# A change to a kernel

A Trainium2 kernel in raw Bass. Each change is traced through the code before it is run; then its result is given, and at the end why.

## The inputs

From the reference program:

~~~python
D_MODEL = 2048
BATCH = 1
SEQ = 256
DEPTH = 2
N_META = 16
GRID_W = 64
EPS = 1e-6
NA_HEADS = 8
NA_DIM = 128
NA_WIDTH = NA_HEADS * NA_DIM
WIN_H = 8
WIN_W = 16
NA_QB = 16
NA_KSPAN = NA_QB + WIN_W
ML_HEADS = 4
ML_QK = 128
ML_V = 256
ML_QK_WIDTH = ML_HEADS * ML_QK
ML_WIDTH = ML_HEADS * ML_V
ML_CHUNK = 64
MIX_WIDTH = NA_WIDTH + ML_WIDTH
EVEN_SIZES = (NA_WIDTH, NA_WIDTH, NA_WIDTH, ML_QK_WIDTH, ML_QK_WIDTH, ML_WIDTH, ML_WIDTH, 4 * ML_HEADS)
EVEN_IN = 3 * NA_WIDTH + 2 * ML_QK_WIDTH + 2 * ML_WIDTH + 4 * ML_HEADS
GLA_HEADS = 4
GLA_DK = 256
GLA_DV = 512
GLA_KW = GLA_HEADS * GLA_DK
GLA_VW = GLA_HEADS * GLA_DV
GLA_RANK = 16
GLA_TAU = 16.0
GLA_CHUNK = 64
ODD_SIZES = (GLA_KW, GLA_KW, GLA_VW, GLA_VW, GLA_RANK, GLA_RANK)
ODD_IN = 2 * GLA_KW + 2 * GLA_VW + 2 * GLA_RANK
D_FF = 5632
CONV_W = 3
N_EVEN = (DEPTH + 1) // 2
N_ODD = DEPTH // 2
kernel_name = 'hybrid_natten_mlstm_gla_encoder'
_drawn_inputs = setup_inputs
def setup_inputs(seed: int = 0) -> dict:
    key = jax.random.key(seed)
    ks = jax.random.split(key, 24)
    nrm = lambda kk, shape, scale: jax.random.normal(kk, shape, jnp.float32) * scale
    gain = lambda kk, shape: 1.0 + nrm(kk, shape, 0.02)
    f_bias = jnp.linspace(3.0, 6.0, ML_HEADS, dtype=jnp.float32)
    zeros_h = jnp.zeros((ML_HEADS,), jnp.float32)
    gate_offset = jnp.concatenate([zeros_h, f_bias, zeros_h, f_bias])
    return {
        'x': nrm(ks[0], (BATCH, SEQ, D_MODEL), 1.0),
        'meta_tokens': nrm(ks[1], (N_META, D_MODEL), 1.0),
        'norm_mix': gain(ks[2], (DEPTH, D_MODEL)),
        'norm_ffn': gain(ks[3], (DEPTH, D_MODEL)),
        'ab_w_in': nrm(ks[4], (N_EVEN, D_MODEL, EVEN_IN), D_MODEL ** -0.5),
        'ab_gate_bias': nrm(ks[5], (N_EVEN, 4 * ML_HEADS), 0.01) + gate_offset,
        'ab_q_gain': gain(ks[6], (N_EVEN, NA_DIM)),
        'ab_k_gain': gain(ks[7], (N_EVEN, NA_DIM)),
        'ab_rel_bias': nrm(ks[8], (N_EVEN, NA_HEADS, 2 * WIN_H - 1, 2 * WIN_W - 1), 0.02),
        'ab_ml_gain': gain(ks[9], (N_EVEN, ML_WIDTH)),
        'ab_w_out': nrm(ks[10], (N_EVEN, MIX_WIDTH, D_MODEL), MIX_WIDTH ** -0.5),
        'c_w_in': nrm(ks[11], (N_ODD, D_MODEL, ODD_IN), D_MODEL ** -0.5),
        'c_gate_up': nrm(ks[12], (N_ODD, 2, GLA_RANK, GLA_KW), GLA_RANK ** -0.5),
        'c_gate_bias': nrm(ks[13], (N_ODD, 2, GLA_KW), 0.1),
        'c_head_gain': gain(ks[14], (N_ODD, GLA_VW)),
        'c_w_out': nrm(ks[15], (N_ODD, GLA_VW, D_MODEL), GLA_VW ** -0.5),
        'ffn_w_up': nrm(ks[16], (DEPTH, D_MODEL, 2 * D_FF), D_MODEL ** -0.5),
        'ffn_conv_w': nrm(ks[17], (DEPTH, CONV_W, 2 * D_FF), CONV_W ** -0.5),
        'ffn_conv_b': nrm(ks[18], (DEPTH, 2 * D_FF), 0.01),
        'ffn_w_down': nrm(ks[19], (DEPTH, D_FF, D_MODEL), D_FF ** -0.5),
    }
def setup_inputs(seed=0):
    import zlib
    import numpy as np
    out = dict(_drawn_inputs(seed))
    spreads = {}
    factors = {'ab_q_gain': 8.0,
     'ab_k_gain': 8.0,
     'ab_rel_bias': 49.058,
     'ab_ml_gain': 5.2,
     'c_gate_bias': 2.868,
     'c_head_gain': 19.691,
     'ffn_conv_b': 5.145,
     'norm_ffn': 4.345}
    for name, (base, spread) in spreads.items():
        noise = np.random.default_rng([zlib.crc32(name.encode()), seed]).standard_normal(out[name].shape)
        drawn = base * np.exp(spread * noise) if base else spread * noise
        out[name] = __import__('jax').numpy.asarray(drawn.astype(out[name].dtype))
    for name, factor in factors.items():
        out[name] = (out[name] * factor).astype(out[name].dtype)
    return out
~~~

## The kernel

This version passes the check below. Parts that the changes do not touch are left out, as marked.

~~~python
import numpy as np
import concourse.bass as bass
from concourse import mybir
from contextlib import ExitStack
F32 = mybir.dt.float32
F32R = mybir.dt.float32r
BF16 = mybir.dt.bfloat16
U16 = mybir.dt.uint16
ALU = mybir.AluOpType
ACT = mybir.ActivationFunctionType
AX = mybir.AxisListType
P = 128
D = 2048
# ... lines 14 to 19 stand in the diff
NA_HEADS, ML_HEADS, GLA_HEADS = 8, 4, 4
NA_UNITS = 2 * NA_HEADS
NA_SCALE = 128 ** -0.5
ML_SCALE = 128 ** -0.5
GLA_SCALE = 256 ** -0.5
# ... lines 25 to 34 left out
LEVELS = [("in", H) for H in (1, 2, 4, 8, 16, 32, 64)] + [("edge", META), ("edge", META + P)]
# ... lines 36 to 48 left out
def build(nc, x, meta_tokens, norm_mix, norm_ffn, ab_w_in, ab_gate_bias, ab_q_gain, ab_k_gain,
# ... lines 50 to 53 left out
    def add(name, w, ks, iters, evac, row0=0, col0=0, x0=0, t0=0, **kw):
        ng = 8 // len(ks)
        gemms.append(dict(name=name, w=w, row0=row0, ks=ks, ng=ng, gs=len(ks), iters=iters, col0=col0, evac=evac,
                          x0=x0, t0=t0, it0=state["it"], gr0=state["gr"], **kw))
        state["it"] += iters
        state["gr"] += iters * ng
    full, half = [4, 4, 4, 4], [4, 4]
# ... lines 61 to 64 left out
    def ffn(layer, ready, up_t0, down_t0):
        f0 = 0
        for part, nt in enumerate(PARTS):
            add(f"up{layer}{part}", ffn_w_up[layer], full, nt // 2, "conv", col0=f0 * P, t0=up_t0,
                layer=layer, f0=f0, ready=ready)
            add(f"down{layer}{part}", ffn_w_down[layer], full if nt == 16 else [4, 4, 3, 3], 4, "resid",
# ... lines 71 to 81 stand in the diff
        g["c0"] = conv_it
        if g["evac"] == "conv":
            conv_it += g["iters"]
    for g, before in zip(gemms[1:], gemms):
# ... lines 86 to 90 left out
    with ctx:
        place = {"at": 16512}
        def sb(name, shape, dt=F32, at=None):
            size = int(np.prod(shape[1:])) * (2 if dt in (BF16, U16) else 4)
            if at is None:
                at = place["at"]
                place["at"] = (at + size + 31) // 32 * 32
            assert at + size <= 229344, (name, at, size)
            return nc.alloc_sbuf_tensor_at(name, shape, dt, offset=at)
        h = sb("h", [P, KT, T])
        act_hi = sb("act_hi", [P, KT, T], F32R)
        act_lo = sb("act_lo", [P, KT, T], F32R)
# ... lines 103 to 106 left out
        ones = sb("ones", [P, P])
        vec = sb("vec", [P, V_N])
        conv = sb("conv", [P, 2, 4, 2 * FT])
# ... lines 110 to 116 stand in the diff
        TB = T * 4
        proj = sb("proj", [P, 48, T], at=zone)
        v_tok = sb("v_tok", [P, 3, D], at=zone + 48 * TB)
        M = zone + 48 * TB + 3 * D * 4
# ... lines 121 to 131 left out
        e_rr = sb("e_rr", [P, T], at=M + 16 * TB)
# ... lines 133 to 137 left out
        y_ml = sb("y_ml", [P, 8, T], at=zone + 32 * TB)
        q_rev = sb("q_rev", [P, NA_HEADS, T], at=zone + 24 * TB)
        sq2 = sb("sq2", [P, 2, T], at=M + 2 * TB)
        rt2 = sb("rt2", [P, 2, T], at=M + 4 * TB)
# ... lines 142 to 144 left out
        bias = sb("bias", [P, 4, T], at=zone + 44 * TB)
# ... lines 146 to 150 left out
        bc = sb("bc", [P, 2, 8, T], at=zone + 16 * TB)
# ... lines 152 to 155 left out
        at_t = sb("at_t", [P, 2, 2, T], at=M + 8 * TB)
        at_m = sb("at_m", [META, 2, T], at=M + 12 * TB)
# ... lines 158 to 169 left out
        ps = ctx.enter_context(nc.psum_tensor("ps", [P, 8, 512], F32))
        pm = [ps[:, 4 + b, :] for b in range(4)]
        names = {}
        def S(name):
            if name not in names:
                names[name] = ctx.enter_context(nc.semaphore(name))
            return names[name]
        landed = [S(f"weights_landed{j}") for j in range(4)]
        all_sems = """const_done tok_in0 tok_in1 tok_in2 tok_in3 param_in conv_in tail_in gup_in hi_done split_done used bank_free u_ready conv_mid gates_done
            silu_done mid_done mid_split act_chain dve_chain pool_chain xT_done h_built par_done par_evac
            sq_ready sq_added ss_ready rt_ready rs_ready x_hi act_ready n_ready tail_scaled tail_done tail_evac
            vt_done vt_copied vg_stored qk_sq qk_ss qk_rt qk_ready bias_in0 bias_in1 bias_in2 bias_in3 bias_ready
# ... lines 182 to 188 stand in the diff
            S(n)
        def bcast(ap, n, at=1):
            dims = [list(v) for v in ap.ap]
            dims.insert(at, [0, n])
            return bass.AP(ap.tensor, ap.offset, dims)
        def strided(ap, dims):
            return bass.AP(ap.tensor, ap.offset, [list(ap.ap[0])] + dims)
        units = []
        for hd in range(GLA_HEADS):
# ... lines 198 to 201 left out
        def level_span(l):
            kind, H = LEVELS[l]
# ... lines 204 to 230 left out
        def o_tile(n):
            hd, e = n // 4, n % 4
            return proj[:, (2 * hd + e) if e < 2 else (8 + 2 * hd + e - 2), :]
# ... lines 234 to 238 left out
        for k in range(4):
# ... lines 240 to 261 stand in the diff
        def cb(hd, d):
# ... lines 263 to 271 left out
        def _(sp):
            def fetch(g, i, s, wait=True):
                n = g["w"].shape[1]
                grp, c = s // g["gs"], s % g["gs"]
# ... lines 276 to 381 left out
        def _(act):
# ... lines 383 to 422 left out
            def gemm(g, first=None, beside=None, last_beside=None):
                def body(i, nxt, ni, side=None, late=False):
                    for s in range(8):
                        if side:
                            advance(side)
                        if s + 3 < 8:
                            hi(g, i, s + 3)
                        elif nxt:
                            hi(nxt, ni, s + 3 - 8)
                        if late:
                            if s >= 6:
                                evac(g, i, s - 6)
                        elif s % g["gs"] == g["gs"] - 1:
                            evac(g, i, s // g["gs"])
                last, start = g["iters"] - 1, 0
                if first:
                    body(0, g, 1, first, late=True)
                    finish(first)
                    start = 1
                if beside:
                    for i in range(start, last):
                        body(i, g, i + 1, beside)
                else:
                    with act.Fori(start, last) as i:
                        body(i, g, i + 1)
                body(last, g["next"], 0, beside or last_beside)
# ... lines 449 to 460 left out
            def norm(n):
                g = G[NORM_BEFORE[n]]
                act.wait_ge(S("used"), 8 * (g["it0"] + g["iters"]))
                for k in range(NORM_EARLY[n], KT):
                    norm_high(n, k)
            def norm_side(n):
                for q in range(4):
                    A(sq[:, 4 * q:4 * q + 4, :], h[:, 4 * q:4 * q + 4, :], ACT.Square).then_inc(S("sq_ready"), 1)
# ... lines 469 to 475 stand in the diff
                    act.wait_ge(S("par_done"), 2)
                    flat = conv[:, :, :, :].rearrange("p a b c -> p (a b c)")
                    A(flat[:, 0:440], pm[2][:, 0:440], ACT.Copy)
                    A(flat[:, 440:704], pm[3][:, 0:264], ACT.Copy).then_inc(S("par_evac"), 1)
                    yield
            def vt_copy(n, b):
                act.wait_ge(S("vt_done"), n + 1)
# ... lines 483 to 495 left out
            def even():
                M_ = ML_HEADS
                for t in range(EVEN_TICKS):
# ... lines 499 to 536 left out
                    if hd is not None:
# ... lines 538 to 540 left out
                        if hd:
                            act.wait_ge(S("po_ss"), hd)
                        A(e_sq[:, :, :], y_ml[:, 2 * hd:2 * hd + 2, :], ACT.Square).then_inc(S("po_sq"), 1)
                        act.wait_ge(S("bank_free"), 2 + G["na_in"]["gr0"])
                        o_ = proj[:, 40 + 2 * hd:42 + 2 * hd, :]
                        A(o_, o_, ACT.Sigmoid).then_inc(S("po_gate"), 1)
                    hd = at_tick(t, MIX0 + 10, PER_HEAD, M_)
                    if hd is not None:
# ... lines 549 to 566 stand in the diff
                        load_bias(n)
                    if t == META0 + 1:
                        act.wait_ge(S("nm_max"), 1)
                        A(na_m[:, :, :], na_m[:, :, :], ACT.Exp).then_inc(S("nm_exp"), 1)
                    if t == META0 + 2:
                        act.wait_ge(S("nm_ptdone"), 1)
                        A(na_mt[:, :, :], pm[3][0:META, P:2 * P], ACT.Copy).then_inc(S("nm_ptcopied"), 1)
                        act.wait_ge(S("nm_ptcopied"), 1)
                    n = at_tick(t, NA0 + 1, 1, NA_UNITS)
                    if n is not None:
                        act.wait_ge(S("na_max"), n + 1)
                        A(na_p[:, n % 2, :], na_s[:, n % 2, :], ACT.Exp, bias=col[:, n % 2:n % 2 + 1],
# ... lines 579 to 585 stand in the diff
                        act.wait_ge(S("na_ptdone"), n + 1)
                        if hd >= 2:
                            act.wait_ge(S("na_pv"), hd - 1)
                        if qt == 0:
                            A(pt_m[:, hd % 2, 0:META], na_mt[:, hd, :], ACT.Copy)
# ... lines 591 to 597 stand in the diff
                            act.wait_ge(S("act_ready"), 24 + hd - 3)
                        A(ntmp[:, hd % 4, :], pm[3][:, 0:T], ACT.Copy).then_inc(S("na_stored"), 1)
                        act.wait_ge(S("na_stored"), hd + 1)
                        A(act_hi[:, 8 + hd, :], ntmp[:, hd % 4, :], ACT.Copy).then_inc(S("x_hi"), 1)
                    yield
            act.wait_ge(S("par_done"), 1)
            A(vec[:, :], pm[0][:, 0:V_N], ACT.Copy).then_inc(S("par_evac"), 1)
            act.wait_ge(S("const_done"), 3)
            act.wait_ge(S("par_evac"), 1)
            for k in range(0, KT, 2):
# ... lines 608 to 611 left out
                if k % 4 == 2 and k < 12:
                    s = k // 4
                    act.wait_ge(landed[s], 16)
                    A(w_hi[:, s, :], raw[:, s, :], ACT.Copy).then_inc(S("hi_done"), 1)
                if k == 2:
                    load_more()
# ... lines 618 to 627 stand in the diff
            def ffn_stage(layer, n):
# ... lines 629 to 637 left out
            def gates_side():
                yield from norm_side(2)
                yield
                act.wait_ge(S("gup_in"), 1)
                for j in range(2):
                    act.dma_start(gup[RANK * j:RANK * (j + 1), j, :], c_gate_up[0, j]).then_inc(S("gup_in"), 16)
                yield
            def decays():
                for q in range(8):
# ... lines 647 to 658 left out
                    chain.link(A(ge[:, :, :], ge[:, :, :], ACT.Exp, scale=-1.0))
# ... lines 660 to 666 stand in the diff
                            t0, t1 = level_span(units[level_units[v]][2])
# ... lines 668 to 670 left out
                            A(e, e, ACT.Exp, scale=1.0 / GLA_TAU).then_inc(S("gl_exp"), 1)
                    if t % 4 == 1 and 5 <= t <= 33:
                        for m in range(2):
                            vt_copy(16 + (t - 5) // 2 + m, 2 + m)
# ... lines 675 to 712 stand in the diff
            high(15)
            gemm(G["gl_out1"], last_beside=norm_early(3))
# ... lines 715 to 728 left out
        def _(dve):
            chain = Chain(dve, S("dve_chain"))
# ... lines 731 to 737 stand in the diff
                dve.wait_ge(S("hi_done"), (it + g["it0"]) * 8 + (s + 1))
                V.tensor_tensor(w_lo[:, s % 4, 0:kc * 256], raw[:, s % 4, 0:kc * 256],
                                w_hi[:, s % 4, 0:kc * 256].bitcast(F32), ALU.subtract).then_inc(S("split_done"), 1)
            def evac(g, i, grp):
                n = i + g["it0"]
                pair = grp % 2
                t0 = g["t0"]
                banks = ps[:, 2 * pair:2 * pair + 2, 0:T - t0]
                dve.wait_ge(S("used"), n * 8 + g["gs"] * (grp + 1))
                if g["evac"] == "resid":
                    hh = h[:, bass.ds(i * (2 * g["ng"]) + 2 * grp, 2), t0:T]
# ... lines 749 to 762 stand in the diff
                o0 = META if t0 else 0
                b1 = max(o0, 1)
                V.tensor_tensor(un[:, grp, :, t0:T], banks, rs, ALU.mult).then_inc(S("u_ready"), 1)
                dve.wait_ge(S("u_ready"), c * 2 + (grp + 1))
                dve.sem_inc(S("bank_free"), 1)
                dve.wait_ge(S("conv_mid"), c * 2 + (grp + 1))
# ... lines 769 to 833 left out
            def norm_side(n):
                for t in range(5):
                    if t == 1 and n in (0, 2):
                        o, w = (0, GATES) if n == 0 else (GATES, LRS)
                        dve.wait_ge(S("tail_in"), 48)
                        V.tensor_tensor(tail_w[:, :, o:o + w], tail_w[:, :, o:o + w],
                                        bcast(vec[:, NORM_V[n]:NORM_V[n] + KT], w, 2), ALU.mult).then_inc(S("tail_scaled"), 1)
                    yield
                dve.wait_ge(S("rt_ready"), n + 1)
                V.reciprocal(rstd[:, :], rstd[:, :]).then_inc(S("rs_ready"), 1)
                dve.wait_ge(S("rs_ready"), n + 1)
                yield
                if n in (0, 2):
                    w = GATES if n == 0 else LRS
                    dve.wait_ge(S("tail_done"), n // 2 + 1)
                    ins = V.tensor_tensor(tail[0:w, :], pm[1][0:w, 0:T], rstd[0:w, :], ALU.mult)
                    if n == 0:
                        link(ins)
                        ins = V.tensor_scalar(tail[0:w, :], tail[0:w, :], gate_b[:, :], None, ALU.add)
                    ins.then_inc(S("tail_evac"), 1)
                    yield
# ... lines 855 to 918 left out
                V.tensor_reduce(col[:, n % 2:n % 2 + 1], na_s[:, n % 2, :], AX.X, ALU.max, negate=True).then_inc(S("na_max"), 1)
# ... lines 920 to 923 left out
                V.tensor_scalar(na_p[:, n % 2, :], na_p[:, n % 2, :], c, None, ALU.mult).then_inc(S("na_norm"), 1)
# ... lines 925 to 928 left out
            def even():
                one = bass.AP(ones, 0, [[P, ML_HEADS], [0, T]])
                for t in range(EVEN_TICKS):
# ... lines 932 to 953 left out
                    if hd is not None:
                        dve.wait_ge(S("po_rt"), hd + 1)
                        link(V.reciprocal(e_rr[:, :], e_rr[:, :]))
                        for k in (2 * hd, 2 * hd + 1):
                            link(V.scalar_tensor_tensor(y_ml[:, k, :], y_ml[:, k, :], vec[:, V_ML + k:V_ML + k + 1], e_rr[:, :],
# ... lines 959 to 965 stand in the diff
                        meta_queries()
                    n = at_tick(t, NA0 + 1, 1, NA_UNITS)
# ... lines 968 to 974 stand in the diff
            def decays():
                onesT = bass.AP(ones, 0, [[P, P], [0, T]])
                for q in range(8):
# ... lines 978 to 983 left out
                    for m in range(2):
                        v = turn(bc[:, :, k + m, :], j)
                        ins = V.tensor_tensor_scan(v, onesT, v, 0.0, ALU.mult, ALU.add)
                    ins.then_inc(S("b_done"), 1)
# ... lines 988 to 998 stand in the diff
                    if v >= 2:
# ... lines 1000 to 1002 left out
                    V.tensor_tensor(o, b, r, ALU.subtract).then_inc(S("gl_dsub"), 1)
# ... lines 1004 to 1009 left out
                def take(u):
# ... lines 1011 to 1015 left out
                    diag = strided(at_t[:, s, 0, META:META + P], [[T + P, 2], [1, P]])
                    if d is None:
                        if hd >= 2:
                            dve.wait_ge(S("gl_pv"), 4 * (hd - 1))
                        V.scalar_tensor_tensor(at_m[:, s, 0:META], b[0:META, 2 * P:2 * P + META], 2.0, ident[0:META, 0:META],
                                               ALU.mult, ALU.mult)
                        ins = V.scalar_tensor_tensor(diag, strided(b, [[P, 2], [1, P]]), 2.0, bcast(ident[:, :], 2),
                                                     ALU.mult, ALU.mult)
                        ins.then_inc(S("gl_cp"), 1)
# ... lines 1025 to 1034 stand in the diff
                        else:
                            ins = V.tensor_copy(at_t[:, s, 0, 0:META], b[:, 0:META])
# ... lines 1037 to 1042 left out
                for t in range(GL_TICKS):
# ... lines 1044 to 1053 left out
                    for k in LOW.get(t, ()):
                        low_gla(k)
# ... lines 1056 to 1071 stand in the diff
                norm_low(0, k)
                if k % 4 == 3 and k < 12:
                    lo(gemms[0], 0, k // 4)
# ... lines 1075 to 1084 stand in the diff
            def ffn_stage(layer, n):
# ... lines 1086 to 1091 left out
            ffn_stage(0, 1)
# ... lines 1093 to 1104 stand in the diff
                low_gla(k)
# ... lines 1106 to 1109 left out
        def _(pe):
            mm = nc.tensor.matmul
            tr = nc.tensor.transpose
            def gemm(g, first=None, beside=None, last_beside=None):
                mid = g.get("mid")
                xh, xl = (g_hi, g_lo) if mid else (act_hi, act_lo)
                t0 = g["t0"]
# ... lines 1117 to 1155 left out
            def norm_side(n):
                for t in range(4):
                    yield
                pe.wait_ge(S("sq_added"), 3 * n + 3)
                for k in range(4):
                    ins = mm(pm[0][:, 0:T], ones[:, :], sq[:, k, :], start=(k == 0), stop=(k == 3))
                ins.then_inc(S("ss_ready"), 1)
                yield
                if n in (0, 2):
                    o, w = (0, GATES) if n == 0 else (GATES, LRS)
                    pe.wait_ge(S("tail_scaled"), n // 2 + 1)
                    for k in range(KT):
                        ins = mm(pm[1][0:w, 0:T], tail_w[:, k, o:o + w], h[:, k, :], start=(k == 0), stop=(k == KT - 1))
                    ins.then_inc(S("tail_done"), 1)
                    yield
                if n == 0:
                    pe.wait_ge(S("conv_in"), 16 * 8)
                    for j in range(8):
                        b = pm[2] if j < 5 else pm[3]
                        ins = tr(b[:, 88 * (j % 5):88 * (j % 5 + 1)], stage[0:88, j, :], ident[0:88, 0:88])
                    ins.then_inc(S("par_done"), 1)
                    yield
# ... lines 1178 to 1181 left out
            def weigh(o, v0, ptt, ptm):
                mm(o, v_tok[0:META, 0, v0:v0 + P], ptm, start=True, stop=False)
                mm(o, v_tok[:, 1, v0:v0 + P], ptt[:, 0, :], start=False, stop=False)
                return mm(o, v_tok[:, 2, v0:v0 + P], ptt[:, 1, :], start=False, stop=True)
            def even():
                gr = G["na_in"]["gr0"]
                for t in range(EVEN_TICKS):
# ... lines 1189 to 1233 left out
                    if u is not None:
# ... lines 1235 to 1241 left out
                        tr(b[:, P:P + tn], ml_sum[0:tn, META + P:T], ident[0:tn, 0:tn]).then_inc(S("ml_ptdone"), 1)
                    hd = at_tick(t, MIX0 + 9, PER_HEAD, ML_HEADS)
                    if hd is not None:
                        pe.wait_ge(S("po_sq"), hd + 1)
# ... lines 1246 to 1252 stand in the diff
                            pe.wait_ge(S("qk_rt"), k)
                        else:
                            pe.wait_ge(S("ml_ptcopied"), 3 * ML_HEADS)
# ... lines 1256 to 1258 left out
                    for n, b in EVEN_VT.get(t, ()):
# ... lines 1260 to 1267 left out
                        elif n < 10:
                            pe.wait_ge(S("po_rt"), ML_HEADS)
# ... lines 1270 to 1276 stand in the diff
                        for hd in range(NA_HEADS):
# ... lines 1278 to 1285 left out
                    if n is not None:
                        hd, qt = n // 2, n % 2
                        t0 = TILES[1 + qt][0]
                        if n < 2:
                            pe.wait_ge(S("vt_copied"), 12)
# ... lines 1291 to 1297 stand in the diff
                            pe.wait_ge(S("na_ptcopied"), n)
                        b = pm[2]
# ... lines 1300 to 1306 stand in the diff
                            pe.wait_ge(S("nm_ptcopied"), 1)
                        else:
                            pe.wait_ge(S("na_stored"), hd)
                        pe.wait_ge(S("vt_copied"), sum(len(v) for q, v in EVEN_VT.items() if q < t))
                        weigh(pm[3][:, 0:T], hd * P, pt[:, hd % 2], pt_m[:, hd % 2, :]).then_inc(S("na_pv"), 1)
                    yield
            def decays():
                pe.wait_ge(S("tail_evac"), 2)
                pe.wait_ge(S("gup_in"), 33)
                for q in range(8):
# ... lines 1317 to 1321 left out
                    ins.then_inc(S("gu_mm"), 1)
# ... lines 1323 to 1341 stand in the diff
                            vt(n + m, ntmp[:, (n + m) % 4, :], 2 + m)
                    if t in WEIGH:
# ... lines 1344 to 1347 left out
                        if n >= 2:
# ... lines 1349 to 1355 stand in the diff
            def squares(hd):
# ... lines 1357 to 1363 stand in the diff
                b = pm[u % 2]
                if u >= 2:
                    pe.wait_ge(S("gl_cp"), u - 1)
                if d is None:
                    L, R = proj[:, 8 + 2 * hd:10 + 2 * hd, :], proj[:, 2 * hd:2 * hd + 2, :]
                    kind, H = "in", 1
                else:
                    v = levels_before[u]
                    pe.wait_ge(S("gl_dmul"), v + 1)
# ... lines 1373 to 1383 stand in the diff
                    gram(b[0:META, 0:P], 0, META, META + P, P, L, R)
# ... lines 1385 to 1388 left out
            pe.wait_ge(S("const_done"), 3)
# ... lines 1390 to 1410 left out
                gemm(G[f"up{layer}2"])
# ... lines 1412 to 1421 stand in the diff
            ffn_stage(1, 3)
            def ending():
                for t in range(8 * 4 + 6):
                    for b in range(2):
                        q = at_tick(t, 8 + 1 + 2 * b, 8, 4)
                        if q is not None:
                            n, t0 = 2 * q + b, TILES[1 + b][0]
# ... lines 1429 to 1456 left out
~~~

## The check

Each version is built for the chip and then run in the instruction-level simulator with its race detector on. The run must end, and the outputs must be finite and agree with the reference within bounds. A version can fail by a data race, a semaphore race, a deadlock, NaN or inf, wrong values, a read of memory that it has not written, or a refusal by the build. The simulator fills memory that was never written with NaN and refuses most reads of bytes that still belong to an earlier tile.

## Change 1, to the kernel above

~~~diff
--- before.py
+++ after.py
@@ -14,6 +14,7 @@
 KT = D // P
 SEQ, META = 256, 16
 T = SEQ + META
+Q0 = META - 2
 TILES = [(0, META), (META, P), (META + P, P)]
 EPS = 1e-6
 GRID_W, WIN_W, WIN_H, ROWS = 64, 16, 8, SEQ // 64
@@ -71,11 +72,13 @@
                 row0=f0, t0=down_t0, mid=True)
             f0 += nt
     ffn(0, 32, 0, 0)
-    add("qk_in", c_w_in[0], full, 4, "store", p0=0, ready=48)
-    add("vr_in", c_w_in[0], full, 8, "store", col0=16 * P, p0=16, ready=48, v_groups=8)
-    add("gl_out0", c_w_out[0], half, 2, "resid", ready=64, t0=META - 2)
-    add("gl_out1", c_w_out[0], half, 2, "resid", row0=8, x0=8, ready=72, t0=META - 2)
-    ffn(1, 80, META - 2, META)
+    add("q_in", c_w_in[0], full, 2, "store", p0=0, ready=48, t0=Q0)
+    add("k_in", c_w_in[0], full, 2, "store", col0=8 * P, p0=8, ready=48)
+    add("v_in", c_w_in[0], full, 4, "v", col0=16 * P, ready=48)
+    add("r_in", c_w_in[0], full, 4, "store", col0=32 * P, p0=32, ready=48, t0=Q0)
+    add("gl_out0", c_w_out[0], half, 2, "resid", ready=64, t0=Q0)
+    add("gl_out1", c_w_out[0], half, 2, "resid", row0=8, x0=8, ready=72, t0=Q0)
+    ffn(1, 80, Q0, META)
     G = {g["name"]: g for g in gemms}
     conv_it = 0
     for g in gemms:
@@ -110,7 +113,7 @@
         tail_w = sb("tail_w", [P, KT, GATES + LRS])
         tail = sb("tail", [LRS, T])
         gate_b = sb("gate_b", [GATES, 1])
-        eps = sb("eps", [P, 1])
+        eps = sb("eps", [P, 2])
         ntmp = sb("ntmp", [P, 4, T])
         rstd = sb("rstd", [P, T])
         zone = place["at"]
@@ -182,7 +185,7 @@
             na_scores na_biased na_max na_exp na_norm na_ptdone na_ptcopied na_pv na_stored mask_done
             nm_scores nm_max nm_exp nm_norm nm_ptdone nm_ptcopied
             ml_sel ml_c ml_cbk ml_ln ml_nm ml_en ml_cols ml_colc ml_cb ml_scores ml_x_done ml_w_done ml_pn ml_used
-            ml_ptdone ml_ptcopied ml_pv ml_stored ml_made po_sq po_ss po_ssc po_rt po_gate q_scaled
+            ml_ptdone ml_ptcopied ml_pv ml_stored ml_made po_sq po_ss po_ssc po_rt po_gate
             gu_mm gu_x gu_ln b_done gl_dsub gl_psub gl_exp gl_dmul gl_pmul gl_g gl_cp gl_pv gl_stored
             lmask_done out_done out_evac out_sent sel_done""".split()
         for n in all_sems:
@@ -240,22 +243,25 @@
             WEIGH[33 + k], WEIGH[37 + k], WEIGH[54 + k], WEIGH[72 + k] = k, 4 + k, 8 + k, 12 + k
         SQUARE = {43: 0, 45: 1, 59: 2, 76: 3}
         SILU = {41: 0, 48: 1, 56: 2, 64: 3}
-        MAKE = {45: (0, 1), 46: (2, 3), 49: (4, 5), 50: (6, 7), 61: (8, 9), 62: (10, 11),
+        MAKE = {45: (0,), 46: (1,), 47: (2,), 48: (3,), 50: (4,), 51: (5,), 52: (6,), 53: (7,),
+                61: (8,), 62: (9,), 63: (10,), 64: (11,),
                 78: (12, 13), 79: (14, 15)}
-        HIGH = {66: (8, 9), 67: (10, 11), 79: (12, 13)}
-        LOW = {67: (8, 9), 68: (10, 11)}
+        HIGH = {61: range(0, 4), 62: range(4, 8), 66: (8, 9), 67: (10, 11), 79: (12, 13)}
+        LOW = {61: range(0, 4), 62: range(4, 8), 67: (8, 9), 68: (10, 11)}
         NORM_V = [V_MIX, V_FFN, V_MIX + KT, V_FFN + KT]
         NORM_READY = [0, 32, 48, 80]
         NORM_EARLY = [0, 8, 12, 8]
         NORM_BEFORE = [None, "na_out", "down02", "gl_out1"]
         VT_COL = [1024 + P * n for n in range(8)] + [P * n for n in range(8)] + [P * n for n in range(16)]
         EVEN_TICKS = 72
-        EVEN_VT = {1: ((0, 2), (1, 3)), 2: ((2, 2), (3, 3)), 3: ((4, 2),), 4: ((5, 3),), 5: ((6, 2),), 6: ((7, 3),),
-                   48: ((8, 0), (9, 1)), 49: ((10, 0), (11, 1)), 56: ((12, 3),), 58: ((13, 3),), 60: ((14, 3),), 62: ((15, 3),)}
+        EVEN_VT = {2: ((0, 2), (1, 3)), 3: ((2, 2), (3, 3)), 4: ((4, 2),), 5: ((5, 3),), 6: ((6, 2),), 7: ((7, 3),),
+                   48: ((8, 0), (9, 1)), 49: ((10, 0), (11, 1)), 57: ((12, 3),), 59: ((13, 3),), 61: ((14, 3),), 63: ((15, 3),)}
         CB0 = 4
         MIX0, UNIT, PER_HEAD = 9, 2, 6
-        QK0 = 40
-        META0, NA0 = 48, 52
+        QK0 = 35
+        BIAS0 = 44
+        META0, NA0 = 51, 52
+        Y_SPLIT = {53: range(0, 4), 54: range(4, 8)}
         def at_tick(t, start, every, count):
             n = (t - start) // every
             return n if (t - start) % every == 0 and 0 <= n < count else None
@@ -469,7 +475,7 @@
                     yield
                 yield
                 act.wait_ge(S("ss_ready"), n + 1)
-                A(rstd[:, :], pm[0][:, 0:T], ACT.Sqrt, bias=eps[:, :], scale=1.0 / D).then_inc(S("rt_ready"), 1)
+                A(rstd[:, :], pm[0][:, 0:T], ACT.Sqrt, bias=eps[:, 0:1], scale=1.0 / D).then_inc(S("rt_ready"), 1)
                 yield
                 if n == 0:
                     yield
@@ -549,18 +555,18 @@
                         act.wait_ge(S("po_ss"), hd + 1)
                         if hd:
                             act.wait_ge(S("ml_made"), 2 * hd)
-                        A(e_rr[:, :], pm[0][:, 0:T], ACT.Sqrt, bias=eps[:, :], scale=1.0 / 256).then_inc(S("po_rt"), 1)
-                    k = at_tick(t, QK0 + 1, 1, NA_HEADS)
+                        A(e_rr[:, :], pm[0][:, 0:T], ACT.Sqrt, bias=eps[:, 0:1], scale=1.0 / 256).then_inc(S("po_rt"), 1)
+                    k = at_tick(t, QK0 + 2, 2, NA_HEADS)
                     if k is not None:
                         act.wait_ge(S("qk_ss"), k + 1)
                         if k:
                             act.wait_ge(S("qk_ready"), k)
-                        A(rt2[:, :, :], ps[:, 6:8, 0:T], ACT.Sqrt, bias=eps[:, :], scale=1.0 / P).then_inc(S("qk_rt"), 1)
-                    k = at_tick(t, QK0, 1, NA_HEADS)
+                        A(rt2[:, :, :], ps[:, 6:8, 0:T], ACT.Sqrt, bias=eps[:, 0:1], scale=1.0 / P).then_inc(S("qk_rt"), 1)
+                    k = at_tick(t, QK0, 2, NA_HEADS)
                     if k is not None:
-                        act.wait_ge(S("bank_free"), 2 + G["na_in"]["gr0"] + 8)
+                        act.wait_ge(S("bank_free"), 2 + G["na_in"]["gr0"] + 4 + k // 2 + 1)
                         A(sq2[:, :, :], qk[:, :, k, :], ACT.Square).then_inc(S("qk_sq"), 1)
-                    n = at_tick(t, QK0 + 4, 1, 4)
+                    n = at_tick(t, BIAS0, 1, 4)
                     if n is not None:
                         if n == 0:
                             act.wait_ge(S("ml_made"), 8)
@@ -579,7 +585,7 @@
                           accum_out=col[:, 2 + n % 2:3 + n % 2]).then_inc(S("na_exp"), 1)
                         if n + 4 < NA_UNITS:
                             load_bias(n + 4)
-                    n = at_tick(t, NA0 + 2, 1, NA_UNITS)
+                    n = at_tick(t, NA0 + 3, 1, NA_UNITS)
                     if n is not None:
                         hd, qt = n // 2, n % 2
                         t0 = TILES[1 + qt][0]
@@ -591,7 +597,11 @@
                         A(pt_m[:, hd % 2, t0:t0 + P], pm[2][0:META, 2 * P:3 * P][:, ::-1], ACT.Copy)
                         A(pt[:, hd % 2, :, t0:t0 + P], strided(pm[2][:, P - 1:P], [[P, 2], [-1, P]]),
                           ACT.Copy).then_inc(S("na_ptcopied"), 1)
-                    hd = at_tick(t, NA0 + 4, 2, NA_HEADS)
+                    for k in Y_SPLIT.get(t, ()):
+                        act.wait_ge(S("used"), 8 * (G["ml_out"]["it0"] - 1) + 5 + k // 4)
+                        act.wait_ge(S("ml_made"), k + 1)
+                        A(act_hi[:, k, :], y_ml[:, k, :], ACT.Copy).then_inc(S("x_hi"), 1)
+                    hd = at_tick(t, NA0 + 5, 2, NA_HEADS)
                     if hd is not None:
                         act.wait_ge(S("na_pv"), hd + 1)
                         if hd >= 4:
@@ -618,10 +628,6 @@
             mixers = even()
             gemm(G["ml_in"], first=norm_side(0), last_beside=mixers)
             gemm(G["na_in"], beside=mixers)
-            act.wait_ge(S("used"), 8 * G["ml_out"]["it0"])
-            for k in range(8):
-                act.wait_ge(S("ml_made"), k + 1)
-                A(act_hi[:, k, :], y_ml[:, k, :], ACT.Copy).then_inc(S("x_hi"), 1)
             gemm(G["ml_out"], beside=mixers)
             finish(mixers)
             gemm(G["na_out"], last_beside=norm_early(1))
@@ -660,7 +666,6 @@
                     A(ge[:, :, :], ge[:, :, :], ACT.Ln, bias=1.0).then_inc(S("gu_ln"), 1)
                     yield
             def gla():
-                A(proj[:, 0:8, :], proj[:, 0:8, :], ACT.Copy, scale=GLA_SCALE).then_inc(S("q_scaled"), 1)
                 for t in range(GL_TICKS):
                     for v in ((0, 1) if t == 0 else (t + 1,)):
                         if v < len(level_units):
@@ -675,38 +680,38 @@
                     if t - 1 in WEIGH:
                         n = WEIGH[t - 1]
                         act.wait_ge(S("gl_pv"), n + 1)
-                        A(o_tile(n), pm[2 + n % 2][:, 0:T], ACT.Copy).then_inc(S("gl_stored"), 1)
+                        A(o_tile(n)[:, Q0:T], pm[2 + n % 2][:, Q0:T], ACT.Copy).then_inc(S("gl_stored"), 1)
                     if t in SILU:
                         hd = SILU[t]
-                        act.wait_ge(S("bank_free"), 2 + G["vr_in"]["gr0"] + 8 + 2 * (hd + 1))
-                        g4 = proj[:, 32 + 4 * hd:36 + 4 * hd, :]
+                        act.wait_ge(S("bank_free"), 2 + G["v_in"]["gr0"] + 8 + 2 * (hd + 1))
+                        g4 = proj[:, 32 + 4 * hd:36 + 4 * hd, Q0:T]
                         A(g4, g4, ACT.Silu).then_inc(S("po_gate"), 1)
                     if t in SQUARE:
                         hd = SQUARE[t]
                         act.wait_ge(S("gl_stored"), 4 * hd + 4)
                         for j in range(2):
                             b = 2 * hd if j == 0 else 8 + 2 * hd
-                            ins = A(bc[:, j, 2 * hd:2 * hd + 2, :], proj[:, b:b + 2, :], ACT.Square)
+                            ins = A(bc[:, j, 2 * hd:2 * hd + 2, Q0:T], proj[:, b:b + 2, Q0:T], ACT.Square, scale=GLA_SCALE)
                         ins.then_inc(S("po_sq"), 1)
                     if t - 1 in SQUARE:
                         hd = SQUARE[t - 1]
                         act.wait_ge(S("po_ss"), 4 + hd + 1)
-                        A(bc[:, 0, 2 * hd, :], pm[2 + hd % 2][:, 0:T], ACT.Sqrt, bias=eps[:, :],
-                          scale=1.0 / 512).then_inc(S("po_rt"), 1)
+                        A(bc[:, 0, 2 * hd, Q0:T], pm[2 + hd % 2][:, Q0:T], ACT.Sqrt, bias=eps[:, 1:2],
+                          scale=1.0 / (512 * GLA_SCALE ** 2)).then_inc(S("po_rt"), 1)
                     for k in HIGH.get(t, ()):
                         high(k)
                     yield
             def high(k):
                 act.wait_ge(S("n_ready"), k + 1)
-                A(act_hi[:, k, :], o_tile(k), ACT.Copy).then_inc(S("x_hi"), 1)
+                act.wait_ge(S("used"), 8 * (G["gl_out0"]["it0"] - 1) + 5 + k // 4)
+                A(act_hi[:, k, Q0:T], o_tile(k)[:, Q0:T], ACT.Copy).then_inc(S("x_hi"), 1)
             decay = decays()
-            gemm(G["qk_in"], first=gates_side(), beside=decay)
+            gemm(G["q_in"], first=gates_side(), beside=decay)
+            gemm(G["k_in"], beside=decay)
             finish(decay)
             mixer = gla()
-            gemm(G["vr_in"], beside=mixer)
-            act.wait_ge(S("used"), 8 * G["gl_out0"]["it0"])
-            for k in range(8):
-                high(k)
+            gemm(G["v_in"], beside=mixer)
+            gemm(G["r_in"], beside=mixer)
             gemm(G["gl_out0"], beside=mixer)
             finish(mixer)
             high(14)
@@ -731,7 +736,8 @@
             V = nc.vector
             link = chain.link
             V.memset(ones[:, :], 1.0).then_inc(S("const_done"), 1)
-            V.memset(eps[:, :], EPS).then_inc(S("const_done"), 1)
+            V.memset(eps[:, 0:1], EPS)
+            V.memset(eps[:, 1:2], EPS / GLA_SCALE ** 2).then_inc(S("const_done"), 1)
             dve.sem_inc(S("bank_free"), 2)
             def lo(g, it, s):
                 kc = g["ks"][s % g["gs"]]
@@ -749,14 +755,14 @@
                     V.tensor_tensor(hh, banks, hh, ALU.add).then_inc(S("bank_free"), 1)
                     return
                 rs = bcast(rstd[:, t0:T], 2)
+                if g["evac"] == "v":
+                    gi = g["ng"] * i + grp
+                    if gi >= 2:
+                        dve.wait_ge(S("vt_done"), 16 + 2 * gi - 2)
+                    V.tensor_tensor(ntmp[:, 2 * (gi % 2):2 * (gi % 2) + 2, :], banks, rs, ALU.mult).then_inc(S("bank_free"), 1)
+                    return
                 if g["evac"] == "store":
-                    gi = g["ng"] * i + grp if isinstance(i, int) else None
-                    if g.get("v_groups") and gi < g["v_groups"]:
-                        if gi >= 2:
-                            dve.wait_ge(S("vt_done"), 16 + 2 * gi - 2)
-                        V.tensor_tensor(ntmp[:, 2 * (gi % 2):2 * (gi % 2) + 2, :], banks, rs, ALU.mult).then_inc(S("bank_free"), 1)
-                        return
-                    o = proj[:, bass.ds(i * 4 + (g["p0"] + 2 * grp), 2), :]
+                    o = proj[:, bass.ds(i * 4 + (g["p0"] + 2 * grp), 2), t0:T]
                     V.tensor_tensor(o, banks, rs, ALU.mult).then_inc(S("bank_free"), 1)
                     return
                 c = i + g["c0"]
@@ -959,7 +965,7 @@
                                                         ALU.mult, ALU.mult))
                             dve.wait_ge(S("po_gate"), hd + 1)
                             V.tensor_tensor(y_ml[:, k, :], y_ml[:, k, :], proj[:, 40 + k, :], ALU.mult).then_inc(S("ml_made"), 1)
-                    k = at_tick(t, QK0 + 1, 1, NA_HEADS)
+                    k = at_tick(t, QK0 + 2, 2, NA_HEADS)
                     if k is not None:
                         normed(k)
                     if t == META0 + 1:
@@ -968,7 +974,11 @@
                     if n is not None:
                         soft_a(n)
                         soft_b(n)
-                    hd = at_tick(t, NA0 + 4, 2, NA_HEADS)
+                    for k in Y_SPLIT.get(t, ()):
+                        dve.wait_ge(S("x_hi"), KT + k + 1)
+                        V.tensor_tensor(act_lo[:, k, :], y_ml[:, k, :], act_hi[:, k, :].bitcast(F32),
+                                        ALU.subtract).then_inc(S("act_ready"), 1)
+                    hd = at_tick(t, NA0 + 5, 2, NA_HEADS)
                     if hd is not None:
                         low(hd)
                     yield
@@ -988,11 +998,11 @@
                     yield
             def gates_side():
                 dve.wait_ge(S("act_ready"), NORM_READY[2] + KT)
+                V.memset(proj[:, 0:8, 0:Q0], 0.0)
                 V.memset(gup[:, :, :], 0.0).then_inc(S("gup_in"), 1)
                 yield from norm_side(2)
             lev = [u for u in range(len(units)) if units[u][1] is not None]
             def gla():
-                dve.wait_ge(S("q_scaled"), 1)
                 dve.wait_ge(S("b_done"), 8)
                 dve.wait_ge(S("lmask_done"), 14)
                 def sub(v):
@@ -1025,10 +1035,17 @@
                         return
                     kind, H = LEVELS[l]
                     if kind == "in":
+                        q = 0 if d else H
+                        def half(ap, o, n):
+                            v = ap[:, o:o + n].rearrange("p (g b) -> p g b", b=2 * H)
+                            return v[:, :, q:q + H]
                         mk = lmask[:, d, l, :].bitcast(U16)
                         if H <= 8:
-                            V.copy_predicated(at_m[:, s, 0:META], mk[0:META, 0:META], b[0:META, 2 * P:2 * P + META])
-                        ins = V.copy_predicated(diag, bcast(mk, 2), strided(b, [[P, 2], [1, P]]))
+                            V.copy_predicated(half(at_m[:, s, :], 0, META), half(mk[0:META, :], 0, META),
+                                              b[0:META, P:P + META // 2].rearrange("p (g b) -> p g b", b=H))
+                        for a in range(2):
+                            ins = V.copy_predicated(half(at_t[:, s, a, :], META + a * P, P), half(mk, 0, P),
+                                                    b[:, a * P // 2:(a + 1) * P // 2].rearrange("p (g b) -> p g b", b=H))
                     elif H == META:
                         if d == 0:
                             ins = V.tensor_copy(at_m[:, s, META:META + P], b[0:META, 0:P])
@@ -1056,16 +1073,16 @@
                     yield
             def make(k):
                 hd = k // 4
-                rr, o = bc[:, 0, 2 * hd, :], o_tile(k)
+                rr, o = bc[:, 0, 2 * hd, Q0:T], o_tile(k)[:, Q0:T]
                 if k % 4 == 0:
                     dve.wait_ge(S("po_rt"), 4 + hd + 1)
                     dve.wait_ge(S("po_gate"), 4 + hd + 1)
                     link(V.reciprocal(rr, rr))
                 link(V.scalar_tensor_tensor(o, o, vec[:, V_GLA + k:V_GLA + k + 1], rr, ALU.mult, ALU.mult))
-                V.tensor_tensor(o, o, proj[:, 32 + k, :], ALU.mult).then_inc(S("n_ready"), 1)
+                V.tensor_tensor(o, o, proj[:, 32 + k, Q0:T], ALU.mult).then_inc(S("n_ready"), 1)
             def low_gla(k):
                 dve.wait_ge(S("x_hi"), 64 + k + 1)
-                V.tensor_tensor(act_lo[:, k, :], o_tile(k), act_hi[:, k, :].bitcast(F32),
+                V.tensor_tensor(act_lo[:, k, Q0:T], o_tile(k)[:, Q0:T], act_hi[:, k, Q0:T].bitcast(F32),
                                 ALU.subtract).then_inc(S("act_ready"), 1)
             dve.wait_ge(S("par_evac"), 1)
             for k in range(KT):
@@ -1075,10 +1092,6 @@
             mixers = even()
             gemm(G["ml_in"], first=norm_side(0), last_beside=mixers)
             gemm(G["na_in"], beside=mixers)
-            for k in range(8):
-                dve.wait_ge(S("x_hi"), KT + k + 1)
-                V.tensor_tensor(act_lo[:, k, :], y_ml[:, k, :], act_hi[:, k, :].bitcast(F32),
-                                ALU.subtract).then_inc(S("act_ready"), 1)
             gemm(G["ml_out"], beside=mixers)
             finish(mixers)
             gemm(G["na_out"], last_beside=norm_early(1))
@@ -1093,12 +1106,12 @@
             gemm(G["down02"], last_beside=norm_early(2))
             norm(2)
             decay = decays()
-            gemm(G["qk_in"], first=gates_side(), beside=decay)
+            gemm(G["q_in"], first=gates_side(), beside=decay)
+            gemm(G["k_in"], beside=decay)
             finish(decay)
             mixer = gla()
-            gemm(G["vr_in"], beside=mixer)
-            for k in range(8):
-                low_gla(k)
+            gemm(G["v_in"], beside=mixer)
+            gemm(G["r_in"], beside=mixer)
             gemm(G["gl_out0"], beside=mixer)
             finish(mixer)
             for k in range(12, 16):
@@ -1246,7 +1259,7 @@
                         for j in range(2):
                             ins = mm(pm[0][:, 0:T], ones[:, :], e_sq[:, j, :], start=(j == 0), stop=(j == 1))
                         ins.then_inc(S("po_ss"), 1)
-                    k = at_tick(t, QK0, 1, NA_HEADS)
+                    k = at_tick(t, QK0 + 1, 2, NA_HEADS)
                     if k is not None:
                         pe.wait_ge(S("qk_sq"), k + 1)
                         if k:
@@ -1270,7 +1283,7 @@
                         elif n < 12:
                             pe.wait_ge(S("vt_copied"), n - 1)
                         else:
-                            pe.wait_ge(S("na_stored"), (t - NA0 - 3) // 2 + 1)
+                            pe.wait_ge(S("na_stored"), (t - NA0 - 4) // 2 + 1)
                         vt(n, proj[:, E_ML[n] if n < 8 else E_NA[n - 8], :], b)
                     if t == META0:
                         pe.wait_ge(S("qk_ready"), NA_HEADS)
@@ -1291,7 +1304,7 @@
                         else:
                             pe.wait_ge(S("na_biased"), n - 1)
                         mm(pm[n % 2][:, 0:T], q_rev[:, hd, t0:t0 + P], proj[:, 8 + hd, :], start=True, stop=True).then_inc(S("na_scores"), 1)
-                    n = at_tick(t, NA0 + 1, 1, NA_UNITS)
+                    n = at_tick(t, NA0 + 2, 1, NA_UNITS)
                     if n is not None:
                         pe.wait_ge(S("na_norm"), n + 1)
                         if n >= 1:
@@ -1300,7 +1313,7 @@
                         tr(b[0:META, 2 * P:3 * P], na_p[:, n % 2, 0:META], ident[:, :])
                         tr(b[:, 0:P], na_p[:, n % 2, META:META + P], ident[:, :])
                         tr(b[:, P:2 * P], na_p[:, n % 2, META + P:T], ident[:, :]).then_inc(S("na_ptdone"), 1)
-                    hd = at_tick(t, NA0 + 3, 2, NA_HEADS)
+                    hd = at_tick(t, NA0 + 4, 2, NA_HEADS)
                     if hd is not None:
                         pe.wait_ge(S("na_ptcopied"), 2 * hd + 2)
                         if hd == 0:
@@ -1323,19 +1336,23 @@
                     yield
                     yield
                     yield
-            def gram(o, l0, ln, r0, rn, L, R):
+            def gram(o, l0, ln, r0, rn, L, R, half=None):
                 for j in range(2):
-                    ins = mm(o, L[:, j, l0:l0 + ln], R[:, j, r0:r0 + rn], start=(j == 0), stop=(j == 1))
+                    r = R[:, j, r0:r0 + rn]
+                    if half:
+                        H, q = half
+                        r = r.rearrange("p (g b) -> p g b", b=2 * H)[:, :, q:q + H]
+                    ins = mm(o, L[:, j, l0:l0 + ln], r, start=(j == 0), stop=(j == 1))
                 return ins
             def gla():
-                pe.wait_ge(S("q_scaled"), 1)
+                pe.wait_ge(S("bank_free"), 2 + G["v_in"]["gr0"])
                 pe.wait_ge(S("gu_x"), 8)
                 for t in range(GL_TICKS):
                     for u in (UNITS_AT[t] if t < len(UNITS_AT) else ()):
                         unit(u)
                     if t % 4 == 0 and 4 <= t <= 32:
                         n = 16 + (t - 4) // 2
-                        pe.wait_ge(S("bank_free"), 2 + G["vr_in"]["gr0"] + t // 4)
+                        pe.wait_ge(S("bank_free"), 2 + G["v_in"]["gr0"] + t // 4)
                         if n >= 18:
                             pe.wait_ge(S("vt_copied"), n)
                         for m in range(2):
@@ -1349,7 +1366,7 @@
                             pe.wait_ge(S("gl_stored"), n - 1)
                         if hd >= 2:
                             pe.wait_ge(S("po_rt"), 4 + hd)
-                        weigh(pm[2 + n % 2][:, 0:T], n * P, at_t[:, hd % 2], at_m[:, hd % 2, :]).then_inc(S("gl_pv"), 1)
+                        weigh(pm[2 + n % 2][:, Q0:T], n * P, at_t[:, hd % 2, :, Q0:T], at_m[:, hd % 2, Q0:T]).then_inc(S("gl_pv"), 1)
                     if t in SQUARE:
                         squares(SQUARE[t])
                     yield
@@ -1357,7 +1374,7 @@
                 pe.wait_ge(S("po_sq"), 4 + hd + 1)
                 pe.wait_ge(S("gl_stored"), 4 * hd + 4)
                 for j in range(4):
-                    ins = mm(pm[2 + hd % 2][:, 0:T], ones[:, :], bc[:, j // 2, 2 * hd + j % 2, :], start=(j == 0), stop=(j == 3))
+                    ins = mm(pm[2 + hd % 2][:, Q0:T], ones[:, :], bc[:, j // 2, 2 * hd + j % 2, Q0:T], start=(j == 0), stop=(j == 3))
                 ins.then_inc(S("po_ss"), 1)
             def unit(u):
                 hd, d, l = units[u]
@@ -1373,11 +1390,16 @@
                     pe.wait_ge(S("gl_pmul"), v + 1)
                     L = R = gl_x[:, v % 2]
                     kind, H = LEVELS[l]
-                if kind == "in":
-                    if H <= 8:
-                        gram(b[0:META, 2 * P:2 * P + META], 0, META, 0, META, L, R)
+                if d is None:
+                    gram(b[0:META, 2 * P:2 * P + META], 0, META, 0, META, L, R)
                     gram(b[:, 0:P], META, P, META, P, L, R)
                     ins = gram(b[:, P:2 * P], META + P, P, META + P, P, L, R)
+                elif kind == "in":
+                    half = (H, 0 if d else H)
+                    if H <= 8:
+                        gram(b[0:META, P:P + META // 2], 0, META, 0, META, L, R, half)
+                    gram(b[:, 0:P // 2], META, P, META, P, L, R, half)
+                    ins = gram(b[:, P // 2:P], META + P, P, META + P, P, L, R, half)
                 elif H == META:
                     ins = gram(b[0:META, 0:P], 0, META, META, P, L, R) if d == 0 else gram(b[:, 0:META], META, P, 0, META, L, R)
                 elif d == 0:
@@ -1412,10 +1434,12 @@
             ffn_stage(0, 1)
             gemm(G["down02"])
             decay = decays()
-            gemm(G["qk_in"], first=norm_side(2), beside=decay)
+            gemm(G["q_in"], first=norm_side(2), beside=decay)
+            gemm(G["k_in"], beside=decay)
             finish(decay)
             mixer = gla()
-            gemm(G["vr_in"], beside=mixer)
+            gemm(G["v_in"], beside=mixer)
+            gemm(G["r_in"], beside=mixer)
             gemm(G["gl_out0"], beside=mixer)
             finish(mixer)
             gemm(G["gl_out1"])
~~~

### Trace

1. Inventory, in diff order.
- `Q0 = 14`.
- `qk_in` and `vr_in` split into `q_in`, `k_in`, `v_in`, `r_in`; q and r use t0=14.
- `eps` becomes [P,2]; `q_scaled` dropped.
- MAKE, HIGH, LOW, EVEN_VT, QK0, BIAS0, META0 and Y_SPLIT rescheduled.
- ACT: `eps` slices, QK every 2 ticks, `na_ptcopied` NA0+2 to NA0+3, Y_SPLIT in the mixer, store NA0+4 to NA0+5, GLA on Q0:T, `high` gains a `used` wait.
- DVE: two eps memsets, "v" evac, memset of `proj[:, 0:8, 0:Q0]`, half-width predicated copies, moved splits.
- PE: QK at QK0+1, transposes NA0+1 to NA0+2, pv NA0+3 to NA0+4, `gram` with `half`.

2. GEMM split. With full ks, ng=2, so one iteration makes 4 tiles. `q_in` makes tiles 0..7 in 2 iterations, `k_in` 8..15, `v_in` 8 groups through `ntmp`, and `r_in` tiles 32..47 from column 32P. The old i=4 of `vr_in` gave 4*4+16=32, the same tile. SILU's count `v_in.gr0 + 8 + 2*(hd+1)` covers the r groups. The indices agree.

3. Scale. Square with `scale=GLA_SCALE` gives s²o². Sqrt with 1/(512 s²) and bias EPS/s² gives sqrt(sum o²/512 + EPS/s²), so o times its reciprocal equals the normalised scaled value. The algebra holds. The second eps memset carries the increment and follows the first on the in-order Vector queue, so the const_done total stays the same.

4. Do the removed `q_scaled` waits leave q unordered? PE waits `bank_free` at `2 + v_in.gr0`, past every q and k evacuation, and the memset is earlier on the same Vector queue. The DVE and Pool multiplies follow `gl_dsub`, then `gl_exp`. The memset waits for act_ready 64, the same guard as the `gup` memset. Whether `sq` overlaps tiles 0..7 is in left-out lines.

5. `high(k)` in mid-GEMM. In the last `r_in` iteration, step s=4 reads K tiles 0..3 and s=5 reads 4..7. The wait `8*(it0-1)+5+k//4` demands 5 steps for k=0..3, 6 for 4..7, 7 for 8..11 and 8 for 12..15. Each is exactly the last reader. ACT tick 61 is s=5, where hi up to s=7 has been issued, so PE can reach it. MAKE finishes k=7 at 53. Y_SPLIT at 53 and 54 follows the same formula in na_in's last iteration (ticks 48..55), with ml_made 8 reached near tick 38.

6. QK. Head k needs group 4+k//2, and the wait counts gr0+4+k//2+1, which is right. ACT at 37 runs rt (waits qk_ss 1), then Square k=1 into `sq2`, whose reader is already done. Could PE at 36 write pm[2..3] too early? The po_ss block for hd=3 comes first in that tick (9+9+18=36) and waits po_sq 4. Whether `sq2` at M+2TB meets a live ML buffer at tick 35 is in left-out lines.

7. GLA halves. H=1, d=0: q=1, so queries in the odd half, 64 columns per tile at 0:64 and 64:128, with the meta part at 128:136. The destination halves and the packed source have the same [g, H] shape. H=64: g=1. Forward takes the later half and backward the earlier one. These agree.

8. NA pipeline. `na_p` has two slots, `n % 2`. ACT writes one in `A(na_p[:, n % 2, :], na_s..., ACT.Exp` at tick 53+n. PE reads it in the three `tr(..., na_p[:, n % 2, ...])` at tick 54+n (NA0+2). ACT waits `na_ptdone` at tick 55+n (NA0+3). What keeps exp n+2 from overwriting the slot of n?

9. Old order: ptcopied n ran at NA0+2+n = 54+n with `act.wait_ge(S("na_ptdone"), n + 1)`, one tick before exp n+2 at 55+n. The slot was therefore free.

10. New order, n=0. ACT tick 53: exp 0. Tick 54: exp 1. Tick 55: the exp block stands before the ptcopied block, so exp 2 into slot 0 is issued first, and only then `wait na_ptdone >= 1`. The only wait of exp 2 is `act.wait_ge(S("na_max"), 3)`.

11. Does na_max 3 imply transpose 0 done? It comes from DVE after na_scores 3. PE issues score 2 at tick 54, in the block before the transposes of the same tick. Its completion precedes `tr` of n=0, so this chain stops short of the read.

12. Middle trip, n=6. ACT tick 61 issues exp 8 into slot 0. The last na_ptdone seen is at tick 60, n=5, value 6. PE reads slot 0 at tick 60, after score 8. The same gap appears. Last, n=13: exp 15 at tick 68 writes slot 1, and PE reads slot 1 at 67.

13. Could GEMM waits close it? Reusing a four-slot `w_hi` needs, at ACT tick 54, only PE's step of tick 53, which lies before the transposes of 54. A DVE evacuation waits on `used` only at group ends: every fourth step in na_in, every second in ml_out. Tick 54 is s=6 of na_in, no group end. For 60 (s=4 of an ml_out iteration, gs=2) there is none either. These waits leave those trips open. The first printed lines of `soft_a` are missing; whether they hold a na_ptdone wait cannot be seen, and the old schedule did not need one.

14. Correction on the likely timing: the transpose is short and DVE's bias and max lie between, so values may come out right. The engines are independent, though, and the Trainium skill's "Trainium Architecture — The Big Picture" says they synchronise only through semaphores, unsynchronised access to the same memory being a hazard. A race detector needs the missing edge.

15. Remaining places. The pv wait on na_ptcopied 2hd+2 at NA0+4 fits ptcopied at 55+n. V transposes at 57, 59, 61, 63 wait na_stored 1, 2, 3, 4, matching stores at 57, 59, 61, 63. Meta at 51 waits qk_ready 8, reached by DVE at 51. No cycle shows.

16. Weighing: the strongest finding is the ACT write of `na_p` slot n%2 by exp n+2 against PE's transposes of n, since the wait that ordered them moved behind it. The forecast is a data race. The remaining doubt is the hidden head of `soft_a`.

Verdict before the run: it fails with a data race (chance of passing: 27 in 100).

### Result

The version failed with a data race.

~~~text
RaceCondition: Single-core race (core 0)
WRITE(na_p_88) without proper synchronization with prior op READ(na_p_88) which is PE instruction #2533, but this WRITE is only synchronized with PE instructions through #2532.
Prior Instruction I-12204 :  PE Matmult wait:S[na_norm]>=1 out=[dt.float32@ps_set+3328:[[4096, 16], [1, 128]]] in=[dt.float32@ident_55_set:[[128, 128], [1, 128]], dt.float32@na_p_88_set:[[544, 128], [1, 16]]] start_tensor_calc=True stop_tensor_calc=True is_transpose=True tile_size=(128, 32) tile_position=(0, 0) 
Current Instruction I-3026 : ACT Activation wait:S[na_max]>=3 out=[dt.float32@na_p_88_set:[[544, 128], [1, 272]], dt.float32@col_94_set+2:[[64, 128], [1, 1]]] in=[dt.float32@na_s_87_set:[[544, 128], [1, 272]], dt.float32@col_94_set:[[64, 128], [1, 1]], 1, 0] func=ActivationFunctionType.Exp  update:S[na_exp]++1
~~~

## Trying a fix

Steps 8 to 10 found this fault. I-3026, waiting `na_max` >= 3, is exp 2. I-12204, PE #2533 waiting `na_norm` >= 1, is unit 0's first transpose from `na_p` slot 0. The repair makes exp n wait for `na_ptdone` >= n - 1 when n >= 2.

~~~diff
--- before.py
+++ after.py
@@ -582,4 +582,6 @@
                     if n is not None:
                         act.wait_ge(S("na_max"), n + 1)
+                        if n >= 2:
+                            act.wait_ge(S("na_ptdone"), n - 1)
                         A(na_p[:, n % 2, :], na_s[:, n % 2, :], ACT.Exp, bias=col[:, n % 2:n % 2 + 1],
                           accum_out=col[:, 2 + n % 2:3 + n % 2]).then_inc(S("na_exp"), 1)
~~~

Count n - 1 is reached by the last of the three transposes of unit n - 2, so all its reads end before exp n. PE issues them at tick 52 + n and ACT waits at 53 + n, so no cycle arises there. The delayed copy stays in place. The remaining risk is a second fault hidden by the first, in the moved QK stage, where `sq2` may meet ML buffers, or in the GLA memset and half-width copies. Chance of passing: 72 in 100.

The patched version passed the check.

The pass confirms that the missing edge was the wait on `na_ptdone`, and none of the forecast's other doubts showed as a fault, though the patched version was not run on a chip. The patch cures the fault and keeps all of the change. It gives up only the overlap of exp n with the transposes of unit n - 2, which one slot cannot allow. No other printed place needs the same wait.

## Why change 1 failed

The rule is that a slot whose last reader runs on another engine may be written again only after a wait that covers that reader. It comes from the race message and from the skill's architecture page: engines are ordered by semaphores alone. Before the change, the copy's own wait for `na_ptdone`, one tick ahead of the exp that reuses the slot, protected these lines. A chip is exposed too. Whether its timing ever loses the data was not run.

The trace in hindsight. The forecast was right. Steps 8 to 12 decided it and hold, including step 11's order of score 2 before the transposes of unit 0.

Step 13 left the head of `soft_a` open; the result shows that no wait there orders this pair. Its four-slot reasoning rested on left-out `hi` lines. Step 6's doubt about `sq2` and step 4's about `sq` also rested on left-out lines. The patched version keeps both layouts and the check accepted it. Step 5's "near tick 38" was an estimate from unprinted lines.

To carry over. When a pipeline stage on one engine is moved a tick later, check which other writes in that engine's order relied on its wait. When the slot's last reader runs on another engine, the write needs a wait, its own or an earlier one in its engine's order, that implies that this read has finished. The wait may be on the reader's own semaphore or on one that follows from it.
